# A change to a kernel

A Trainium2 kernel in raw Bass. Each change is traced through the code before it is run; then its result is given, and at the end why.

## The inputs

From the reference program:

~~~python
D_MODEL = 2048
BATCH = 1
SEQ = 512
DEPTH = 2
DEC_BATCH = 8
DEC_SEQ = 1
PAST_LEN = 4096
PAGE_SIZE = 128
HEAD_DIM = 128
H_HG = 4
H_ML = 6
H_RT = 6
W_HG = H_HG * HEAD_DIM
W_ML = H_ML * HEAD_DIM
W_RT = H_RT * HEAD_DIM
D_MIX = W_HG + W_ML + W_RT
CONV_W = 4
HG_CHUNK = 16
CHUNK = 64
ROPE_BASE = 10000.0
EPS = 1e-6
COL_SIZES = (W_HG, W_HG, W_HG,
             W_ML, W_ML, W_ML, H_ML, H_ML,
             W_RT, W_RT, W_RT,
             D_MIX)
N_IN = sum(COL_SIZES)
kernel_name = 'hymba_hgrn2_mlstm_retnet_step'
_drawn_inputs = setup_inputs
def setup_inputs(seed: int = 0) -> dict:
    key = jax.random.key(seed)
    ks = jax.random.split(key, 24)
    def nrm(k, shape, s):
        return s * jax.random.normal(k, shape, dtype=jnp.float32)
    return {
        'x_prompt': nrm(ks[0], (BATCH, SEQ, D_MODEL), 1.0),
        'x_sample': nrm(ks[1], (DEC_BATCH, DEC_SEQ, D_MODEL), 1.0),
        'state_hgrn': nrm(ks[2], (DEPTH, DEC_BATCH, H_HG, HEAD_DIM, HEAD_DIM), 0.5),
        'state_mlstm_C': nrm(ks[3], (DEPTH, DEC_BATCH, H_ML, HEAD_DIM, HEAD_DIM), 0.5),
        'state_mlstm_n': nrm(ks[4], (DEPTH, DEC_BATCH, H_ML, HEAD_DIM), 0.5),
        'state_mlstm_m': nrm(ks[5], (DEPTH, DEC_BATCH, H_ML), 1.0),
        'state_mlstm_conv': nrm(ks[6], (DEPTH, DEC_BATCH, CONV_W - 1, 2 * W_ML), 1.0),
        'state_ret': nrm(ks[7], (DEPTH, DEC_BATCH, H_RT, HEAD_DIM, HEAD_DIM), 0.5),
        'c_prompt': nrm(ks[8], (BATCH, D_MODEL), 1.0),
        'c_sample': nrm(ks[9], (DEC_BATCH, D_MODEL), 1.0),
        'g_norm': 1.0 + nrm(ks[10], (DEPTH, D_MODEL), 0.02),
        'w_ada': nrm(ks[11], (DEPTH, D_MODEL, 3 * D_MODEL), 0.5 * D_MODEL ** -0.5),
        'b_ada': nrm(ks[12], (DEPTH, 3 * D_MODEL), 0.02),
        'w_in': nrm(ks[13], (DEPTH, D_MODEL, N_IN), D_MODEL ** -0.5),
        'hgrn_lb': nrm(ks[14], (DEPTH, W_HG), 1.0),
        'mlstm_conv_w': nrm(ks[15], (DEPTH, CONV_W, 2 * W_ML), CONV_W ** -0.5),
        'mlstm_conv_b': nrm(ks[16], (DEPTH, 2 * W_ML), 0.02),
        'mlstm_b_i': nrm(ks[17], (DEPTH, H_ML), 0.1),
        'mlstm_b_f': jnp.linspace(3.0, 6.0, H_ML, dtype=jnp.float32)[None, :] + nrm(ks[18], (DEPTH, H_ML), 0.1),
        'mlstm_skip': 1.0 + nrm(ks[19], (DEPTH, W_ML), 0.02),
        'w_gn': 1.0 + nrm(ks[20], (DEPTH, D_MIX), 0.02),
        'w_out': nrm(ks[21], (DEPTH, D_MIX, D_MODEL), D_MIX ** -0.5),
        'g_final': 1.0 + nrm(ks[22], (D_MODEL,), 0.02),
    }
def setup_inputs(seed=0):
    import zlib
    import numpy as np
    out = dict(_drawn_inputs(seed))
    spreads = {}
    factors = {'mlstm_skip': 8.0, 'w_gn': 8.0, 'g_final': 2.826}
    for name, (base, spread) in spreads.items():
        noise = np.random.default_rng([zlib.crc32(name.encode()), seed]).standard_normal(out[name].shape)
        drawn = base * np.exp(spread * noise) if base else spread * noise
        out[name] = __import__('jax').numpy.asarray(drawn.astype(out[name].dtype))
    for name, factor in factors.items():
        out[name] = (out[name] * factor).astype(out[name].dtype)
    return out
~~~

## The kernel

This version passes the check below. Parts that the changes do not touch are left out, as marked.

~~~python
from contextlib import ExitStack
import numpy as np
import concourse.bass as bass
from concourse import mybir
F32 = mybir.dt.float32
F32R = mybir.dt.float32r
U8 = mybir.dt.uint8
ALU = mybir.AluOpType
ACT = mybir.ActivationFunctionType
P = 128
DEPTH, D, T, NS, HD = 2, 2048, 512, 8, 128
KB = D // P
TOK = T + NS
HALF = TOK // 2
CH = 128
NC = T // CH
H_HG, H_ML, H_RT = 4, 6, 6
NH = H_HG + H_ML + H_RT
W_HG, W_ML, W_RT = H_HG * HD, H_ML * HD, H_RT * HD
# ... lines 20 to 29 left out
LEVELS = 7
# ... lines 31 to 37 left out
LOW_CUT = 4
# ... lines 39 to 43 left out
N_PRM = R_LB + DEPTH * H_HG
N_BIAS = 3 * KB + KB
# ... lines 46 to 55 stand in the diff
    i = np.arange(128)
    c = np.zeros((128, N_CST), f)
    c[:, C_ID:C_ID + 128] = np.eye(128)
    for m in range(64):
        c[m + 64, C_ROT + m] = -1.0
        c[m, C_ROT + m + 64] = 1.0
    c[:, C_NEG:C_NEG + 128] = np.where(i[None, :] >= i[:, None], 0.0, -1e30)
    lm = np.zeros((128, LEVELS * 128), f)
    for v in range(LEVELS):
        h = 64 >> v
        same = i[:, None] // (2 * h) == i[None, :] // (2 * h)
        lm[:, 128 * v:128 * v + 128] = same & (i[:, None] // h % 2 == 0) & (i[None, :] // h % 2 == 1)
    inv = (f(10000.0) ** (-np.arange(64, dtype=f) / f(64))).astype(f)
    pos = np.concatenate([np.arange(T, dtype=f), np.full(NS, PAST, f)])
    ang = (pos[None, :] * inv[:, None]).astype(f)
    ang = np.concatenate([ang, ang], 0)
    for j in range(4):
# ... lines 73 to 78 stand in the diff
        hc[h, :, HC_D:HC_D + 128] = np.where(i[None, :] >= i[:, None], np.exp(lg * np.maximum(i[None, :] - i[:, None], 0)), 0)
        hc[h, :, HC_IN:HC_IN + T] = np.exp(lg * (np.arange(T) % CH + 1.0))[None, :]
# ... lines 81 to 94 stand in the diff
            return ctx.enter_context(nc.sbuf_tensor(name, list(shape), dt))
        def sem(name):
            return ctx.enter_context(nc.semaphore(name))
        pj = ctx.enter_context(nc.psum_tensor("pj", [P, 4, 512], F32))
        mx = ctx.enter_context(nc.psum_tensor("mx", [P, 4, 512], F32))
        cst = sb("cst", P, N_CST)
# ... lines 101 to 112 left out
        t1, t2, t3, t4 = (sb(n, P, TOK) for n in ("t1", "t2", "t3", "t4"))
        lev = sb("lev", P, LEVELS, T)
# ... lines 115 to 117 left out
        kt = t2[:, 0:T].rearrange("p (c t) -> p c t", c=NC)
        vt = v[:, 0:NC * (HD + 1)].rearrange("p (c t) -> p c t", c=NC)
        ho = k[:, 0:T].rearrange("p (c t) -> p c t", c=NC)
        st = sb("st", P, NC, HD + 1)
        ss = sb("ss", P, NS, HD)
        ct = sb("ct", P, HD)
        big = lev[:, 4:6, :].rearrange("p a b -> p (a b)")
# ... lines 125 to 137 stand in the diff
        rstd = sb("rstd", P, NC + 1)
        prm = sb("prm", P, N_PRM)
# ... lines 140 to 144 left out
        mod = sb("mod", P, 3 * KB, 9)
# ... lines 146 to 154 stand in the diff
        m6 = sb("m6", H_ML, NS)
        hos = sw
        y_kept = nc.dram_tensor("y_kept", [DEPTH, P, KB * TOK], F32, kind="Internal").ap()
        def y_tile(n):
# ... lines 159 to 164 stand in the diff
        ada_in = [sem(f"ada_in{j}") for j in range(RAW)]
        ada_used = sem("ada_used")
        adb_in = [sem(f"adb_in{j}") for j in range(ADA_SLOTS)]
        raw_in = [sem(f"raw_in{j}") for j in range(2)]
        hi_done, lo_done = sem("hi_done"), sem("lo_done")
        tile_done = sem("tile_done")
        y_saved = sem("y_saved")
        y_in = [sem(f"y_in{j}") for j in range(4)]
        o_hi, o_lo = sem("o_hi"), sem("o_lo")
        xt_ready, xt_taken = sem("xt_ready"), sem("xt_taken")
        silu_c, sct_ready, sct_taken = sem("silu_c"), sem("sct_ready"), sem("sct_taken")
        init_done, c_exp, lb_diff, lb_ln = sem("init_done"), sem("c_exp"), sem("lb_diff"), sem("lb_ln")
        prm_tr, prm_taken = sem("prm_tr"), sem("prm_taken")
        ada_taken, ada_sum, mod_ready = sem("ada_taken"), sem("ada_sum"), sem("mod_ready")
        ms_ready, rs_made = sem("ms_ready"), sem("rs_made")
        sq_ready, sq_used, rs_ready = sem("sq_ready"), sem("sq_used"), sem("rs_ready")
        h_hi, hn_ready, h_ready, hs_ready = sem("h_hi"), sem("hn_ready"), sem("h_ready"), sem("hs_ready")
        taken = sem("taken")
        out_added = sem("out_added")
        head_done = sem("head_done")
        ps = {n: sem("p_" + n) for n in ("rot_q", "rot_k", "score", "tr", "u", "outer", "o", "os", "back", "cback",
                                         "conv", "bcast", "ostr")}
        vs = {n: sem("v_" + n) for n in ("qk", "a", "chain", "ss", "ho", "blk", "lev", "pred", "lf", "b",
                                         "conv_q", "conv_k", "ls", "lsz", "r", "qd", "osc", "nrow", "kw", "d1", "var")}
        as_ = {n: sem("a_" + n) for n in ("vt", "kt", "sr", "l1", "l2", "kk", "eb", "lev", "cvc",
                                          "cvo", "dt", "lg", "silu", "lgz", "z", "ct", "rs")}
        gsem = {n: sem("g_" + n) for n in ("proj", "a1", "v1", "a2", "tr", "col", "v2")}
        state_in, aux_in, stored = sem("state_in"), sem("aux_in"), sem("stored")
        fin_n, fin_t, fin_e, out_st = sem("fin_n"), sem("fin_t"), sem("fin_e"), sem("out_st")
# ... lines 194 to 219 left out
        def _(e):
# ... lines 221 to 232 left out
            for l in range(DEPTH):
# ... lines 234 to 281 left out
                for which, (count, base, kind, cols) in enumerate(GROUPS):
# ... lines 283 to 289 left out
                    def head(i, n0, nxt):
                        src, dst = state[kind]
# ... lines 292 to 296 left out
                        e.wait_ge(stored, (i * per + n0) * 16)
# ... lines 298 to 300 left out
                        e.dma_start(ss[:], src[l, :, bass.ds(i, 1)].rearrange("b h k v -> k (b h) v")).then_inc(state_in, 16)
                        if kind == "rt":
                            if isinstance(i, int) and i == 0:
# ... lines 304 to 314 stand in the diff
                            e.wait_ge(as_["cvo"], n + 1)
                            held(e)
                            for j in range(2):
                                cs = bass.ds(i * HD + j * W_ML, HD)
                                e.dma_start(conv_p[l, 0, :, cs], cvo[0:PAD, j, :]).then_inc(stored, 16)
                                e.dma_start(conv_s[l, :, PAD - 1, cs], cvo[PAD:PAD + NS, j, :]).then_inc(stored, 16)
                        e.wait_ge(vs["ss"], g + 1)
                        held(e)
                        e.dma_start(dst[l, :, bass.ds(i, 1)].rearrange("b h k v -> k (b h) v"), ss[:]).then_inc(stored, 16)
# ... lines 324 to 330 stand in the diff
                            held(e)
                            e.dma_start(c_p[l, 0, bass.ds(i, 1)].rearrange("h v k -> (h v) k"), ct[:]).then_inc(stored, 16)
                        else:
                            e.wait_ge(vs["chain"], g + 1)
                            held(e)
                            out = hg_p if kind == "hg" else rt_p
                            e.dma_start(out[l, 0, bass.ds(i, 1)].rearrange("h k v -> (h k) v"),
                                        st[:, NC - 1, 0:HD]).then_inc(stored, 16)
# ... lines 339 to 381 left out
        def _(e):
            def low(t, par):
                e.wait_ge(hi_done, t + 1)
                w = raw[:, 2 * par:2 * par + 2, :].rearrange("p a b -> p (a b)")
                for c in range(LOW_CUT):
                    cs = slice(c * KB * P // LOW_CUT, (c + 1) * KB * P // LOW_CUT)
# ... lines 388 to 403 left out
        def _(e):
            def quarter(par, part, ready=None, l=0):
# ... lines 406 to 412 left out
                                            start=(kb == 0 and m == 0), stop=(kb == KB - 1 and m == 2))
# ... lines 414 to 419 stand in the diff
                last = tr(mx[:, 2, kb * 9:kb * 9 + 9], crow[:, kb * P:(kb + 1) * P], 9)
# ... lines 421 to 440 left out
            for l in range(DEPTH):
# ... lines 442 to 501 left out
                for count, base, kind, _cols in GROUPS:
                    if kind == "ml":
# ... lines 504 to 514 left out
                        for what in range(3):
                            for c in range(NC):
# ... lines 517 to 523 stand in the diff
                                 lev[0:H_ML, 5, 64:64 + H_ML * NS], start=True, stop=True).then_inc(gsem["tr"], 1)
                        e.wait_ge(gsem["col"], l + 1)
                    def head(i, last_head):
# ... lines 527 to 529 left out
                        def sample_rows():
# ... lines 531 to 537 stand in the diff
                            for c in range(NC):
                                tr(mx[:, 1, c * HD:(c + 1) * HD], v[:, c * CH:(c + 1) * CH], P)
# ... lines 540 to 563 left out
                        def rot(j):
                            def run():
                                e.wait_ge(taken, ht(g, j))
                                src = (x0, x1)[j]
# ... lines 568 to 572 left out
                        def level_scores(vs_range):
                            def run():
                                for lv in vs_range:
# ... lines 576 to 582 left out
                                    for c in range(NC):
                                        cs = slice(c * CH, (c + 1) * CH)
# ... lines 585 to 590 left out
                                    last.then_inc(ps["score"], 1)
                            return run
                        def states_u():
                            e.wait_ge(vs["a"], g + 1)
                            e.wait_ge(vs["blk"], g + 1)
                            e.wait_ge(as_["vt"], g + 1)
                            e.wait_ge(as_["kt"], g + 1)
# ... lines 598 to 634 stand in the diff
                                e.wait_ge(as_["ct"], n + 1)
# ... lines 636 to 647 stand in the diff
                        def ml_conv():
# ... lines 649 to 651 left out
                            last.then_inc(ps["conv"], 1)
# ... lines 653 to 716 left out
        def _(e):
            def act(out, in_, func, **kw):
                return e.activation(out, in_, func, **kw)
# ... lines 720 to 747 left out
            for l in range(DEPTH):
# ... lines 749 to 767 left out
                for kb in range(KB):
                    e.wait_ge(hn_ready, l * KB + kb + 1)
                    act(hh[:, kb, 0:T], (t1, t2)[kb % 2][:, 0:T], ACT.Identity, bias=mod[:, kb, 0:1]).then_inc(h_hi, 1)
                for count, base, kind, _cols in GROUPS:
                    if kind == "ml":
# ... lines 773 to 781 left out
                        act(t3[0:H_ML, :], t3[0:H_ML, :], ACT.Exp, scale=-1.0)
# ... lines 783 to 789 stand in the diff
                        act(g8[:, 0:2, :], g8[:, 4:6, :], ACT.Exp)
                        act(g8[:, 2, :], g8[:, 3, :], ACT.Exp, scale=-1.0).then_inc(gsem["a2"], 1)
                    def head(i, last_head):
# ... lines 793 to 802 left out
                        def rows(scaled):
                            e.wait_ge(ps["tr"], g + 1)
                            act(vt[:, :, 0:HD], mx[:, 1, :].rearrange("p (c d) -> p c d", c=NC), ACT.Copy).then_inc(as_["vt"], 1)
                            if scaled == "ml":
                                e.wait_ge(vs["r"], n + 1)
                                for c in range(NC):
                                    last = act(kt[:, c, :], mx[:, 2, c * HD:(c + 1) * HD], ACT.Copy, scale=sm[:, 4 + c:5 + c])
                            else:
# ... lines 811 to 817 stand in the diff
                            act(dst, dst, ACT.Exp, scale=-1.0)
                            e.drain()
                            return act(dst, dst, ACT.Ln, bias=1.0)
                        def silu(dst, src, name, count):
                            e.wait_ge(vs[name], n + 1)
                            log1p_exp(dst, src).then_inc(as_["lg"], 1)
                            e.wait_ge(vs["ls"], count)
                            act(dst, dst, ACT.Exp).then_inc(as_["silu"], 1)
# ... lines 826 to 911 left out
        def _(e):
            def tt(out, a_, b_, op):
                return e.tensor_tensor(out, a_, b_, op)
            def ts(out, a_, s1, s2, op0, op1=None):
                return e.tensor_scalar(out, a_, s1, s2, op0, op1) if op1 is not None else e.tensor_scalar(out, a_, s1, None, op0)
            def stt(out, a_, s, b_, op0, op1):
                return e.scalar_tensor_tensor(out=out, in0=a_, scalar=s, in1=b_, op0=op0, op1=op1)
            def bc(ap, axis, n):
                return ap.unsqueeze(axis).broadcast_to([*ap.shape[:axis], n, *ap.shape[axis:]])
            def absolute(out, a_):
                return stt(out, a_, -1.0, a_, ALU.mult, ALU.max)
            def chunk_sums(out, a_, r):
                for c in range(NC):
                    cs = slice(c * CH, (c + 1) * CH)
                    e.tensor_tensor_scan(out[:, cs], ones[r, :], a_[:, cs], 0.0, ALU.mult, ALU.add)
            M, A_, S_, MAX, MIN = ALU.mult, ALU.add, ALU.subtract, ALU.max, ALU.min
            e.memset(sct[:], 0.0)
            e.memset(x0[:, 0:PAD], 0.0)
# ... lines 930 to 935 stand in the diff
            ts(e_row, e_row, 1.0, None, A_)
# ... lines 937 to 948 left out
            for l in range(DEPTH):
# ... lines 950 to 989 left out
                for count, base, kind, _cols in GROUPS:
                    if kind == "ml":
# ... lines 992 to 1007 left out
                        tt(g8[:, 4, :], g8[:, 6, :], g8[:, 3, :], S_)
                        tt(g8[:, 5, :], ig[:, T:TOK], g8[:, 3, :], S_)
# ... lines 1010 to 1016 stand in the diff
                        e.tensor_copy(lev[G, 4, :], m_)
# ... lines 1018 to 1023 left out
                        e.drain().then_inc(gsem["v2"], 1)
                        e.wait_ge(gsem["tr"], l + 1)
# ... lines 1026 to 1033 stand in the diff
                        g = i + (l * NH + base)
                        n = i + l * count
                        def log_sigmoid(dst, src, name):
                            stt(dst, src, 0.0, dst, MIN, S_)
                            e.drain().then_inc(vs[name], 1)
# ... lines 1039 to 1046 stand in the diff
                            for b in range(2):
                                tt(t1[:, b * HALF:(b + 1) * HALF], mx[:, 2 * j + b, 0:HALF],
# ... lines 1049 to 1052 left out
                        def conv(j, dst, name):
                            src = (x0, x1)[j]
# ... lines 1055 to 1065 left out
                        if kind == "rt":
# ... lines 1067 to 1074 left out
                            e.wait_ge(ps["score"], scorec(l, kind, i, 1))
# ... lines 1076 to 1078 left out
                        elif kind == "ml":
# ... lines 1080 to 1083 left out
                            for j in range(2):
                                e.tensor_copy(sm[:, 56 + j:57 + j], prm[:, bass.ds(i + (R_CB + j * H_ML), 1)])
                            gh = gcol[:, bass.ds(i, 1)].rearrange("p h w c -> p (h w) c")
# ... lines 1087 to 1093 stand in the diff
                               bc(sm[:, 0:4], 2, CH), A_)
                            e.tensor_copy(lev[:, 2, :], mx[:, 1, :])
# ... lines 1096 to 1118 left out
                        else:
# ... lines 1120 to 1142 left out
                            for lv in range(LEVELS):
                                x = 64 >> lv
                                nb = T // (2 * x)
                                src = t2[:, 0:T].rearrange("p (n y) -> p n y", y=2 * x)
# ... lines 1147 to 1156 left out
                            for lv in range(LEVELS):
# ... lines 1158 to 1164 left out
                                e.drain().then_inc(vs["lev"], 1)
                            for lv in range(-1, LEVELS):
                                e.wait_ge(ps["score"], scorec(l, kind, i, lv + 2))
# ... lines 1168 to 1170 left out
                                else:
                                    held(e)
                                    mk = lmask[:, 128 * lv:128 * lv + 128]
                                    e.copy_predicated(a, bc(mk, 1, NC), bank)
                                e.drain().then_inc(vs["pred"], 1)
# ... lines 1176 to 1200 stand in the diff
                                stt(st[:, c, 0:w], st[:, c - 1, 0:w], sm[:, 16 + c:17 + c], uc, M, A_)
                            e.drain()
                        e.drain().then_inc(vs["chain"], 1)
# ... lines 1204 to 1219 stand in the diff
                            tt(den, den, sm[:, 12:16], MAX)
# ... lines 1221 to 1264 stand in the diff
                                e.drain()
                                tt(var, var, mean, A_)
                                e.drain()
                            ts(var, var, EPS, None, A_)
# ... lines 1269 to 1276 stand in the diff
                                ts(hc_, hc_, bag[r, c, 0:1], rstd[r, c:c + 1], S_, M)
                        e.drain().then_inc(vs["ho"], 1)
                        e.wait_ge(as_["z"], g + 1)
                        tt(z, z, t4[:], M)
# ... lines 1281 to 1297 stand in the diff
                    e.wait_ge(tile_done, l * TILES + 4 * NH + n + 1)
# ... lines 1299 to 1308 left out
            for kb in range(KB):
                stt(o[:, kb, :], o[:, kb, :], bia[:, 3 * KB + kb:3 * KB + kb + 1], t3[:], M, M).then_inc(fin_n, 1)
_IN = ["x_prompt", "x_sample", "state_hgrn", "state_mlstm_C", "state_mlstm_n", "state_mlstm_m", "state_mlstm_conv",
# ... lines 1312 to 1317 left out
def kernel(**inputs):
    import concourse.bacc as bacc
# ... lines 1320 to 1326 stand in the diff
    for i, shape in enumerate(_OUT):
# ... lines 1328 to 1331 left out
~~~

## The check

Each version is built for the chip and then run in the instruction-level simulator with its race detector on. The run must end, and the outputs must be finite and agree with the reference within bounds. A version can fail by a data race, a semaphore race, a deadlock, NaN or inf, wrong values, a read of memory that it has not written, or a refusal by the build. The simulator fills memory that was never written with NaN and refuses most reads of bytes that still belong to an earlier tile. The race detector takes semaphore waits and drains, with what follows from them, as order. Queue order serves between TensorE's matmuls and transposes, except in the row-tile case below; on another engine it does not order a compute instruction's write after an earlier compute instruction's read, whatever the distance. It also counts as data races, when nothing orders them, two engines on one PSUM bank and 32-partition quadrant, reads included; two matmuls from different row tiles of one tiling mode into one bank and quadrant; and two Pool instructions in which different Q7 cores both read or both write the same 16 partitions, the cores being counted from each operand's start partition. A wait on an engine's compute instruction covers its earlier compute instructions. Most reads of SBUF or PSUM bytes last written under another tensor's name are refused, padding included.

## Change 1, to the kernel above

~~~diff
--- before.py
+++ after.py
@@ -46,10 +46,12 @@
 C_ID, C_ROT, C_NEG = 0, 128, 256
 C_SUM = 384
 C_ONE = C_SUM + 9
-N_CST = C_ONE + 128
+C_PAIR = C_ONE + 128
+N_CST = C_PAIR + 2
 HC_D, HC_IN, HC_ST, HC_CD, HC_G = 0, 128, 640, 641, 645
 N_HC = 653
-STORES = {"hg": 2, "ml": 8, "rt": 2}
+GR = 98
+STORES = {"hg": 2, "ml": 9, "rt": 2}
 STORES_PER_LAYER = 3 + sum(n * STORES[t] for n, t in ((H_HG, "hg"), (H_ML, "ml"), (H_RT, "rt")))
 def constants():
     f = np.float32
@@ -73,6 +75,9 @@
         for s in range(9):
             c[32 * j + s, C_SUM + s] = 1.0
     c[:, C_ONE:C_ONE + 128] = 1.0
+    for j in range(4):
+        for s in range(2):
+            c[32 * j + s, C_PAIR + s] = 1.0
     hc = np.zeros((H_RT, 128, N_HC), f)
     for h in range(H_RT):
         lg = np.log1p(-(2.0 ** (-5.0 - h)))
@@ -81,14 +86,11 @@
         hc[h, :, HC_ST] = np.exp(lg * (CH - 1.0 - i))
         hc[h, :, HC_CD:HC_CD + NC] = np.exp(lg * CH)
         hc[h, :, HC_G:HC_G + NS] = np.exp(lg)
-    sel = np.zeros((H_ML, H_ML, HD), f)
-    for h in range(H_ML):
-        sel[h, h] = 1.0
     rp = np.concatenate([np.cos(ang), np.sin(ang)], 1).astype(f)
-    return c, hc, rp, sel, lm
+    return c, hc, rp, lm
 def program(nc, x_prompt, x_sample, st_hg, st_c, st_n, st_m, st_conv, st_rt, c_prompt, c_sample, g_norm,
             w_ada, b_ada, w_in, hgrn_lb, conv_w, conv_b, b_i, b_f, skip, w_gn, w_out, g_final,
-            cst_d, hc_d, rope_d, sel_d, lm_d,
+            cst_d, hc_d, rope_d, lm_d,
             y_p, y_s, hg_p, c_p, n_p, m_p, conv_p, rt_p, hg_s, c_s, n_s, m_s, conv_s, rt_s):
     with ExitStack() as ctx:
         def sb(name, *shape, dt=F32):
@@ -125,13 +127,12 @@
         r6 = lev[0:H_ML, LEVELS - 1, :]
         levf = lev[:].rearrange("p a b -> p (a b)")
         hc, rope_t = levf[:, 0:N_HC], levf[:, N_HC:N_HC + 2 * TOK]
-        selh = sb("selh", H_ML, HD)
         cvr = sb("cvr", NS * PAD, 2, HD)
         cvc = sb("cvc", P, 2, NS * PAD)
         cvo = sb("cvo", PAD + NS, 2, HD)
-        nr = sb("nr", NS, HD)
-        sr = sb("sr", NS, 3, HD)
-        sw = sb("sw", NS, HD)
+        nr = sb("nr", P, HD)
+        sr = sb("sr", P, 3, HD)
+        sw = sb("sw", P, HD)
         sm = sb("sm", P, 64)
         bst = sb("bst", P, NC + 1, 6)
         bag = sb("bag", P, NC + 1, 2)
@@ -146,9 +147,9 @@
         ag = sb("ag", P, KB, 9)
         gw = sb("gw", P, KB, 2 * H_ML)
         gb = sb("gb", P, 2)
-        iw6 = sb("iw6", H_ML, T)
+        iw6 = lev[32:32 + H_ML, LEVELS - 1, :]
         gcol = sb("gcol", P, H_ML, 4, NC)
-        gs = sb("gs", NS, H_ML, 3)
+        gs = sb("gs", P, H_ML, 3)
         gsb = sb("gsb", P, H_ML, NS)
         g8 = sb("g8", H_ML, 12, NS)
         g4 = sb("g4", H_ML, 4, NC)
@@ -159,6 +160,7 @@
             return (t1, t2, t3, t4)[n % 4]
         ident = cst[:, C_ID:C_ID + 128]
         ones = cst[:, C_ONE:C_ONE + 128]
+        pair = cst[0:GR, C_PAIR:C_PAIR + 2]
         ssum = cst[:, C_SUM:C_SUM + 9]
         spare = sem("spare")
         const_in, x_in, prm_in, gates_in = sem("const_in"), sem("x_in"), sem("prm_in"), sem("gates_in")
@@ -304,11 +306,11 @@
                                 e.dma_start(rope_t, rope_d).then_inc(aux_in, 16)
                             e.dma_start(hc, hc_d[bass.ds(i, 1)].rearrange("h p n -> (h p) n")).then_inc(aux_in, 16)
                         if kind == "ml":
-                            e.dma_start(selh[:], sel_d[bass.ds(i, 1)].rearrange("h p n -> (h p) n")).then_inc(aux_in, 16)
                             for j in range(2):
                                 e.dma_start(cvr[:, j, :], st_conv[l, :, :, bass.ds(i * HD + j * W_ML, HD)]
                                             .rearrange("b r d -> (b r) d")).then_inc(aux_in, 16)
-                            e.dma_start(nr[:], st_n[l, :, bass.ds(i, 1)].rearrange("b h d -> (b h) d")).then_inc(aux_in, 16)
+                            for s in range(2):
+                                e.dma_start(nr[s:GR:32, :], st_n[l, s::2, i, :]).then_inc(aux_in, 16)
                         for j in range(2):
                             load(t + 4 + j, j, nxt(j))
                         if kind == "ml":
@@ -324,7 +326,8 @@
                         if kind == "ml":
                             e.wait_ge(vs["nrow"], n + 1)
                             held(e)
-                            e.dma_start(n_s[l, :, bass.ds(i, 1)].rearrange("b h d -> (b h) d"), nr[:]).then_inc(stored, 16)
+                            for s in range(2):
+                                e.dma_start(n_s[l, s::2, i, :], nr[s:GR:32, :]).then_inc(stored, 16)
                             e.dma_start(n_p[l, 0, bass.ds(i, 1)].rearrange("h d -> d h"), st[:, NC - 1, HD:HD + 1],
                                         allow_slow_non_contiguous=True).then_inc(stored, 16)
                             e.wait_ge(as_["ct"], n + 1)
@@ -414,6 +417,8 @@
                 return last
             def tr(out, src, n):
                 return e.transpose(out, src, cst[0:n, C_ID:C_ID + n])
+            def turn(out, src, n):
+                return e.matmul(out, src, cst[0:n, C_ID:C_ID + n], start=True, stop=True)
             e.wait_ge(const_in, 32)
             e.wait_ge(silu_c, 1)
             for kb in range(KB):
@@ -517,7 +522,8 @@
                                 tr(mx[:, 1, (what * NC + c) * 8:(what * NC + c) * 8 + H_ML],
                                    lev[0:H_ML, 2 + what, c * CH:(c + 1) * CH], H_ML)
                         for what in range(3):
-                            tr(mx[0:NS, 2, what * 8:what * 8 + H_ML], g8[:, what, :], H_ML)
+                            for j in range(4):
+                                turn(mx[32 * j:32 * j + 2, 2, what * 8:what * 8 + H_ML], g8[:, what, 2 * j:2 * j + 2], H_ML)
                         e.matmul(mx[:, 3, 0:H_ML * NC], cst[0:H_ML, C_ONE:C_ONE + 128], lev[0:H_ML, 5, 0:H_ML * NC],
                                  start=True, stop=True)
                         e.matmul(mx[:, 3, 64:64 + H_ML * NS], cst[0:H_ML, C_ONE:C_ONE + 128],
@@ -531,7 +537,9 @@
                             e.wait_ge(vs["qk"], g + 1)
                             for j, src in enumerate((x1 if kind == "hg" else q, k, v)):
                                 s0 = PAD + T if (kind == "hg" and j == 0) else T
-                                last = tr(mx[0:NS, 3, j * HD:(j + 1) * HD], src[:, s0:s0 + NS], P)
+                                for s in range(4):
+                                    last = turn(mx[32 * s:32 * s + 2, 3, j * HD:(j + 1) * HD],
+                                                src[:, s0 + 2 * s:s0 + 2 * s + 2], P)
                             return last
                         def v_rows():
                             e.wait_ge(taken, ht(g, 2))
@@ -598,37 +606,39 @@
                             e.wait_ge(as_["sr"], g + 1)
                             w = HD + 1 if kind == "ml" else HD
                             for c in range(NC):
-                                last = e.matmul(mx[:, c // 2, (c % 2) * 129:(c % 2) * 129 + w], kt[:, c, :], vt[:, c, 0:w],
-                                                start=True, stop=True)
+                                last = e.matmul(mx[:, c, 0:w], kt[:, c, :], vt[:, c, 0:w], start=True, stop=True)
                             last.then_inc(ps["u"], 1)
-                            lhs = sw[:] if kind == "ml" else sr[:, 1, :]
-                            for b in range(2):
-                                last = e.matmul(mx[:, 2 + b, :], lhs, big[0:NS, b * 512:(b + 1) * 512], start=True, stop=True)
+                            lhs = sw if kind == "ml" else sr[:, 1, :]
+                            for j in range(4):
+                                r = slice(32 * j, 32 * j + 2)
+                                last = e.matmul(mx[:, j, 256:512], lhs[r, :], big[r, 0:256], start=True, stop=True)
                             last.then_inc(ps["outer"], 1)
                         def outputs():
                             e.wait_ge(vs["chain"], g + 1)
                             w = HD + 1 if kind == "ml" else HD
                             for c in range(NC):
-                                out = mx[:, c // 2, (c % 2) * 129:(c % 2) * 129 + w]
+                                out = mx[:, c, 0:w]
                                 last = e.matmul(out, a[:, c, :], vt[:, c, 0:w], start=True, stop=(c == 0))
                                 if c:
                                     last = e.matmul(out, qd[:, c * CH:(c + 1) * CH], st[:, c - 1, 0:w], start=False, stop=True)
                             last.then_inc(ps["o"], 1)
                             e.wait_ge(vs["ss"], g + 1)
                             if kind == "ml":
-                                for b in range(2):
-                                    last = e.matmul(mx[:, 2 + b, :], cst[0:NS, C_ONE:C_ONE + 128],
-                                                    lev[0:NS, b, :], start=True, stop=True)
+                                for j in range(4):
+                                    r = slice(32 * j, 32 * j + 2)
+                                    last = e.matmul(mx[:, j, 256:512], ones[r, :], lev[r, 0, 0:256], start=True, stop=True)
                             else:
                                 qs = x1[:, PAD + T:PAD + TOK] if kind == "hg" else q[:, T:TOK]
-                                for b in range(2):
-                                    last = e.matmul(mx[0:NS, 2 + b, :], qs,
-                                                    ss[:, 4 * b:4 * b + 4, :].rearrange("p s v -> p (s v)"),
+                                for j in range(4):
+                                    last = e.matmul(mx[32 * j:32 * j + 2, 3, 256:512], qs[:, 2 * j:2 * j + 2],
+                                                    ss[:, 2 * j:2 * j + 2, :].rearrange("p s v -> p (s v)"),
                                                     start=True, stop=True)
                             last.then_inc(ps["os"], 1)
                         def ml_os():
                             e.wait_ge(vs["osc"], n + 1)
-                            tr(mx[0:NS, 2, 0:HD], sm[:, 40:48], P).then_inc(ps["ostr"], 1)
+                            for j in range(4):
+                                last = turn(mx[32 * j:32 * j + 2, 2, 0:HD], sm[:, 40 + 2 * j:42 + 2 * j], P)
+                            last.then_inc(ps["ostr"], 1)
                             tr(mx[:, 3, 128:256], st[:, NC - 1, 0:HD], P).then_inc(ps["cback"], 1)
                         def back():
                             if kind == "ml":
@@ -636,12 +646,13 @@
                             e.wait_ge(vs["ho"], g + 1)
                             for c in range(NC):
                                 tr(mx[:, 2, c * CH:(c + 1) * CH], ho[:, c, :], P)
-                            tr(mx[:, 3, 0:NS], hos[:], NS).then_inc(ps["back"], 1)
+                            tr(mx[:, 3, 0:GR], hos[0:GR, :], GR).then_inc(ps["back"], 1)
                         def ml_first():
                             e.wait_ge(head_done, g + 1)
                             e.wait_ge(aux_in, auxc(l, kind, i))
-                            e.matmul(mx[:, 0, :], selh[:], r6, start=True, stop=True)
-                            e.matmul(mx[:, 1, :], selh[:], iw6[:], start=True, stop=True)
+                            for j, row in enumerate((r6, iw6)):
+                                e.matmul(mx[:, j, :], cst[32 * j:32 * j + H_ML, C_ID + 32 * j + i:C_ID + 32 * j + i + 1]
+                                         .broadcast_to([H_ML, P]), row, start=True, stop=True)
                             for j in range(2):
                                 last = tr(mx[:, 3, 24 * j:24 * j + 24], cvr[:, j, :], NS * PAD)
                             last.then_inc(ps["bcast"], 1)
@@ -783,7 +794,7 @@
                         e.drain()
                         act(t3[0:H_ML, :], t3[0:H_ML, :], ACT.Ln, bias=1.0).then_inc(gsem["a1"], 1)
                         e.wait_ge(gsem["v1"], l + 1)
-                        act(iw6[:], iw6[:], ACT.Exp)
+                        act(iw6, iw6, ACT.Exp)
                         act(lev[0:H_ML, 3, :], lev[0:H_ML, 3, :], ACT.Exp)
                         act(lev[0:H_ML, 4, :], lev[0:H_ML, 4, :], ACT.Exp, scale=-1.0)
                         act(g4[:, 2, :], g4[:, 2, :], ACT.Exp)
@@ -811,7 +822,7 @@
                                 last = act(kt, mx[:, 2, :].rearrange("p (c d) -> p c d", c=NC), ACT.Copy,
                                            scale=hc[:, HC_ST:HC_ST + 1] if scaled == "rt" else 1.0)
                             last.then_inc(as_["kt"], 1)
-                            act(sr[:], mx[0:NS, 3, 0:3 * HD].rearrange("p (j d) -> p j d", j=3), ACT.Copy).then_inc(as_["sr"], 1)
+                            act(sr[0:GR], mx[0:GR, 3, 0:3 * HD].rearrange("p (j d) -> p j d", j=3), ACT.Copy).then_inc(as_["sr"], 1)
                         def log1p_exp(dst, src):
                             act(dst, src, ACT.Abs)
                             e.drain()
@@ -930,6 +941,9 @@
             e.memset(x1[:, 0:PAD], 0.0)
             e.memset(g4[:], 0.0)
             e.memset(bag[:], 1.0)
+            e.memset(gs[:], 1.0)
+            e.memset(nr[:], 0.0)
+            e.memset(mx[:], 0.0)
             e.drain().then_inc(init_done, 1)
             e.sem_inc(head_done, 1)
             e.wait_ge(c_exp, 1)
@@ -1010,7 +1024,7 @@
                         e.tensor_copy(g4[:, 1, :], r6[:, CH - 1:T:CH])
                         e.drain()
                         tt(g4[:, 2, :], g4[:, 1, :], g4[:, 0, :], A_)
-                        tt(iw6[:].rearrange("p (c t) -> p c t", c=NC), r6.rearrange("p (c t) -> p c t", c=NC),
+                        tt(iw6.rearrange("p (c t) -> p c t", c=NC), r6.rearrange("p (c t) -> p c t", c=NC),
                            bc(g4[:, 0, :], 2, CH), A_)
                         tt(lev[G, 3, :].rearrange("p (c t) -> p c t", c=NC), u6.rearrange("p (c t) -> p c t", c=NC),
                            bc(g4[:, 1, :], 2, CH), A_)
@@ -1026,8 +1040,10 @@
                         e.tensor_copy(gcol[:, :, 0:3, :].rearrange("p h w c -> p w c h"),
                                       mx[:, 1, 0:96].rearrange("p (w c x) -> p w c x", w=3, x=8)[:, :, :, 0:H_ML])
                         e.tensor_copy(gcol[:, :, 3, :], mx[:, 3, 0:H_ML * NC].rearrange("p (h c) -> p h c", c=NC))
-                        e.tensor_copy(gs[:].rearrange("p h w -> p w h"),
-                                      mx[0:NS, 2, 0:24].rearrange("p (w x) -> p w x", x=8)[:, :, 0:H_ML])
+                        for j in range(4):
+                            r = slice(32 * j, 32 * j + 2)
+                            e.tensor_copy(gs[r].rearrange("p h w -> p w h"),
+                                          mx[r, 2, 0:24].rearrange("p (w x) -> p w x", x=8)[:, :, 0:H_ML])
                         e.tensor_copy(gsb[:], mx[:, 3, 64:64 + H_ML * NS].rearrange("p (h s) -> p h s", s=NS))
                         e.drain().then_inc(gsem["col"], 1)
                     for i in range(0, count):
@@ -1039,8 +1055,7 @@
                         def gain():
                             e.tensor_copy(sm[:, 32:33], prm[:, bass.ds(i + (R_GN + base), 1)])
                         def blocks(src, dst):
-                            tt(dst.rearrange("p (s d) -> p s d", s=NS), bc(src, 1, NS),
-                               bc(cst[0:NS, C_ID:C_ID + NS], 2, HD), M)
+                            tt(dst.rearrange("p (s d) -> p s d", s=2), bc(src, 1, 2), bc(pair, 2, HD), M)
                         def rope(j, dst):
                             e.wait_ge(ps[("rot_q", "rot_k")[j]], n + 1)
                             tt(dst[:], (x0, x1)[j][:, PAD:PAD + TOK], rope_t[:, 0:TOK], M)
@@ -1087,7 +1102,7 @@
                             e.tensor_copy(sm[:, 0:8].rearrange("p (w c) -> p w c", w=2), gh[:, 0:2, :])
                             e.tensor_copy(sm[:, 12:20].rearrange("p (w c) -> p w c", w=2), gh[:, 2:4, :])
                             e.tensor_copy(sm[:, 24:32], gsb[:, bass.ds(i, 1)].rearrange("p h s -> p (h s)"))
-                            e.tensor_copy(sm[0:NS, 60:63], gs[:, bass.ds(i, 1)].rearrange("p h w -> p (h w)"))
+                            e.tensor_copy(sm[0:GR, 60:63], gs[0:GR, bass.ds(i, 1)].rearrange("p h w -> p (h w)"))
                             e.drain()
                             e.wait_ge(ps["bcast"], n + 1)
                             tt(dt[:].rearrange("p (c t) -> p c t", c=NC), mx[:, 0, :].rearrange("p (c t) -> p c t", c=NC),
@@ -1176,25 +1191,25 @@
                             e.drain().then_inc(vs["a"], 1)
                         e.wait_ge(as_["sr"], g + 1)
                         if kind == "ml":
-                            ts(sw[:], sr[:, 1, :], sm[0:NS, 61:62], None, M)
+                            ts(sw[0:GR], sr[0:GR, 1, :], sm[0:GR, 61:62], None, M)
                             e.drain()
                             e.wait_ge(aux_in, auxc(l, kind, i))
-                            stt(nr[:], nr[:], sm[0:NS, 60:61], sw[:], M, A_)
+                            stt(nr[0:GR], nr[0:GR], sm[0:GR, 60:61], sw[0:GR], M, A_)
                             e.drain().then_inc(vs["nrow"], 1)
-                            e.tensor_tensor_reduce(out=t3[0:NS, 0:HD], in0=nr[:], in1=sr[:, 0, :], scale=1.0, scalar=0.0,
-                                                   op0=M, op1=A_, accum_out=sm[0:NS, 63:64])
-                            ts(sw[:], sr[:, 2, :], sm[0:NS, 61:62], None, M)
+                            e.tensor_tensor_reduce(out=t3[0:GR, 0:HD], in0=nr[0:GR], in1=sr[0:GR, 0, :], scale=1.0, scalar=0.0,
+                                                   op0=M, op1=A_, accum_out=sm[0:GR, 63:64])
+                            ts(sw[0:GR], sr[0:GR, 2, :], sm[0:GR, 61:62], None, M)
                             e.memset(vt[:, :, HD:HD + 1], 1.0)
-                            blocks(sr[:, 1, :], big[0:NS, :])
-                            blocks(sr[:, 0, :], lev[0:NS, 0:2, :].rearrange("p a b -> p (a b)"))
+                            blocks(sr[0:GR, 1, :], big[0:GR, 0:256])
+                            blocks(sr[0:GR, 0, :], lev[0:GR, 0, 0:256])
                         else:
-                            blocks(sr[:, 2, :], big[0:NS, :])
+                            blocks(sr[0:GR, 2, :], big[0:GR, 0:256])
                         e.drain().then_inc(vs["blk"], 1)
                         e.wait_ge(state_in, (g + 1) * 16)
                         e.wait_ge(ps["u"], g + 1)
                         w = HD + 1 if kind == "ml" else HD
                         for c in range(NC):
-                            uc = mx[:, c // 2, (c % 2) * 129:(c % 2) * 129 + w]
+                            uc = mx[:, c, 0:w]
                             if c == 0:
                                 e.tensor_copy(st[:, 0, 0:w], uc)
                             else:
@@ -1204,16 +1219,13 @@
                         tt(ss[:], ss[:], bc(sm[:, 24:32], 2, HD), M)
                         e.drain()
                         e.wait_ge(ps["outer"], g + 1)
-                        tt(ss[:].rearrange("p s v -> p (s v)"), ss[:].rearrange("p s v -> p (s v)"),
-                           mx[:, 2:4, :].rearrange("p b n -> p (b n)"), A_)
+                        ss4 = ss[:].rearrange("p (j s) v -> p j (s v)", s=2)
+                        tt(ss4, ss4, mx[:, 0:4, 256:512], A_)
                         e.drain().then_inc(vs["ss"], 1)
                         e.wait_ge(ps["o"], g + 1)
-                        ov = mx[:, 0:2, 0:258].rearrange("p b (c d) -> p b c d", c=2)
-                        hv = ho.rearrange("p (b c) d -> p b c d", b=2)
                         if kind == "ml":
                             den = sm[:, 34:38]
-                            den4 = den.rearrange("p (b c) -> p b c", b=2)
-                            e.tensor_copy(den4, ov[:, :, :, HD])
+                            e.tensor_copy(den, mx[:, 0:NC, HD])
                             e.drain()
                             absolute(den, den)
                             e.drain()
@@ -1221,44 +1233,41 @@
                             e.drain()
                             e.reciprocal(den, den)
                             e.drain()
-                            tt(hv, ov[:, :, :, 0:HD], den4.unsqueeze(3).broadcast_to([P, 2, 2, HD]), M)
+                            tt(ho, mx[:, 0:NC, 0:HD], bc(den, 2, HD), M)
                         else:
-                            e.tensor_copy(hv, ov[:, :, :, 0:HD])
+                            e.tensor_copy(ho, mx[:, 0:NC, 0:HD])
                         e.drain()
                         e.wait_ge(ps["os"], g + 1)
                         if kind == "ml":
-                            qb = mx[:, 2:4, :].rearrange("p b n -> p (b n)")
-                            tt(big, ss[:].rearrange("p s v -> p (s v)"), qb, M)
+                            tt(big.rearrange("p (j n) -> p j n", j=4), ss4, mx[:, 0:4, 256:512], M)
                             e.drain()
                             e.reduce_sum(sm[:, 40:48], big.rearrange("p (s d) -> p s d", s=NS), axis=mybir.AxisListType.X)
-                            absolute(sm[0:NS, 63:64], sm[0:NS, 63:64])
+                            absolute(sm[0:GR, 63:64], sm[0:GR, 63:64])
                             e.drain().then_inc(vs["osc"], 1)
                             e.wait_ge(as_["lgz"], g + 1)
                             log_sigmoid(t4[:], z, "lsz")
-                            tt(sm[0:NS, 63:64], sm[0:NS, 63:64], sm[0:NS, 62:63], MAX)
-                            e.drain()
-                            e.reciprocal(sm[0:NS, 63:64], sm[0:NS, 63:64])
+                            tt(sm[0:GR, 63:64], sm[0:GR, 63:64], sm[0:GR, 62:63], MAX)
+                            e.drain()
+                            e.reciprocal(sm[0:GR, 63:64], sm[0:GR, 63:64])
                             e.drain()
                             e.wait_ge(ps["ostr"], n + 1)
-                            ts(hos[:], mx[0:NS, 2, 0:HD], sm[0:NS, 63:64], None, M)
+                            ts(hos[0:GR], mx[0:GR, 2, 0:HD], sm[0:GR, 63:64], None, M)
                         else:
-                            tt(big[0:NS, :].rearrange("p (s d) -> p s d", s=NS),
-                               mx[0:NS, 2:4, :].rearrange("p b (s d) -> p (b s) d", d=HD),
-                               bc(cst[0:NS, C_ID:C_ID + NS], 2, HD), M)
+                            tt(big[0:GR, 0:256].rearrange("p (s d) -> p s d", s=2),
+                               mx[0:GR, 3, 256:512].rearrange("p (s d) -> p s d", s=2), bc(pair, 2, HD), M)
                             e.wait_ge(as_["lgz"], g + 1)
                             log_sigmoid(t4[:], z, "lsz")
-                            e.reduce_sum(hos[:], big[0:NS, :].rearrange("p (s d) -> p d s", s=NS),
-                                         axis=mybir.AxisListType.X)
+                            tt(hos[0:GR], big[0:GR, 0:HD], big[0:GR, HD:2 * HD], A_)
                         e.drain()
                         for c in range(NC + 1):
-                            r = slice(0, P if c < NC else NS)
-                            e.bn_stats(bst[r, c, :], ho[:, c, :] if c < NC else hos[:])
+                            r = slice(0, P if c < NC else GR)
+                            e.bn_stats(bst[r, c, :], ho[:, c, :] if c < NC else hos[0:GR])
                         e.drain()
                         for c in range(NC + 1):
-                            r = slice(0, P if c < NC else NS)
+                            r = slice(0, P if c < NC else GR)
                             e.bn_aggr(bag[r, c, :], bst[r, c, :])
                         e.drain()
-                        for r, cs in ((slice(0, P), slice(0, NC)), (slice(0, NS), slice(NC, NC + 1))):
+                        for r, cs in ((slice(0, P), slice(0, NC)), (slice(0, GR), slice(NC, NC + 1))):
                             mean, var = bag[r, cs, 0], bag[r, cs, 1]
                             if kind == "hg":
                                 tt(mean, mean, mean, M)
@@ -1269,8 +1278,8 @@
                         e.drain().then_inc(vs["var"], 1)
                         e.wait_ge(as_["rs"], g + 1)
                         for c in range(NC + 1):
-                            r = slice(0, P if c < NC else NS)
-                            hc_ = ho[:, c, :] if c < NC else hos[:]
+                            r = slice(0, P if c < NC else GR)
+                            hc_ = ho[:, c, :] if c < NC else hos[0:GR]
                             if kind == "hg":
                                 ts(hc_, hc_, rstd[r, c:c + 1], None, M)
                             else:
@@ -1281,17 +1290,20 @@
                         e.drain()
                         e.wait_ge(ps["back"], g + 1)
                         dst = o[:, bass.ds(i + base, 1), :].rearrange("p h t -> p (h t)")
+                        def by_pair(ap):
+                            return ap.rearrange("p (j s) -> p j s", s=2)
+                        ho_s = mx[:, 3, 0:P].rearrange("p (j x) -> p j x", x=32)[:, :, 0:2]
                         if kind == "ml":
                             e.wait_ge(as_["ct"], n + 1)
                             ts(t2[:], q[:], sm[:, 33:34], None, M)
                             e.drain()
                             stt(t2[:, 0:T], mx[:, 2, :], sm[:, 32:33], t2[:, 0:T], M, A_)
-                            stt(t2[:, T:TOK], mx[:, 3, 0:NS], sm[:, 32:33], t2[:, T:TOK], M, A_)
+                            stt(by_pair(t2[:, T:TOK]), ho_s, sm[:, 32:33], by_pair(t2[:, T:TOK]), M, A_)
                             e.drain()
                             tt(dst, t2[:], z, M)
                         else:
                             stt(dst[:, 0:T], mx[:, 2, :], sm[:, 32:33], z[:, 0:T], M, M)
-                            stt(dst[:, T:TOK], mx[:, 3, 0:NS], sm[:, 32:33], z[:, T:TOK], M, M)
+                            stt(by_pair(dst[:, T:TOK]), ho_s, sm[:, 32:33], by_pair(z[:, T:TOK]), M, M)
                         e.drain().then_inc(head_done, 1)
                 for n in range(KB):
                     e.wait_ge(y_in[n % 4], (l * (KB // 4) + n // 4 + 1) * 16)
@@ -1320,7 +1332,7 @@
     from concourse.bass_utils import run_bass_kernel_spmd as run
     nc = bacc.Bacc("TRN2", target_bir_lowering=False, num_devices=1)
     arrays, args = {}, []
-    given = [(n, np.ascontiguousarray(inputs[n])) for n in _IN] + list(zip(("cst", "hc", "rope", "sel", "lm"), constants()))
+    given = [(n, np.ascontiguousarray(inputs[n])) for n in _IN] + list(zip(("cst", "hc", "rope", "lm"), constants()))
     for name, arr in given:
         arrays["in_" + name] = arr
         args.append(nc.dram_tensor("in_" + name, arr.shape, mybir.dt.from_np(arr.dtype), kind="ExternalInput").ap())
~~~

### Trace

1. The diff in order, without judgement.
 - Constants: `C_PAIR` (2 columns) joins `cst`; `GR = 98`; `STORES["ml"]` 8→9; `sel` and its argument go.
 - Buffers: `nr`, `sr`, `sw`, `gs` grow to 128 partitions; `selh` goes; `iw6` becomes `lev[32:38, 6, :]`.
 - DMA: the `selh` load goes; `nr` loads and stores become two, on partitions `s:GR:32`.
 - TensorE gates and rows: `turn` matmuls write partitions 32j..32j+1 of `mx`, banks 2 and 3.
 - `states_u`: u moves from banks 0-1 to banks 0-3 columns 0:w; outer products move from banks 2-3 to banks 0-3 columns 256:512.
 - `outputs`: o in banks 0-3 columns 0:w; os in banks 0-3 (ml) or bank 3 (hg, rt), columns 256:512.
 - `ml_os`, `back`, `ml_first`: paired rows, `GR`-row transpose, broadcast identity column as weights.
 - ScalarE: `iw6` and `sr[0:GR]`.
 - VectorE: memsets of `gs`, `nr`, `mx`; paired views from `gs` to the `dst` writes.

2. Constants and counts. An ml head stores 4 (conv) + 1 (`ss`) + 2 (`nr`) + 1 (`n_p`) + 1 (`c_p`) = 9, which matches `STORES`. Auxiliary loads were 1 + 2 + 1 = 4 and are now 2 + 2 = 4, so a formula counting 4 needs no edit. Both counts close.

3. `nr[s:GR:32, :]`: for s = 0 the partitions are 0, 32, 64, 96; for s = 1 they are 1, 33, 65, 97. `st_n[l, s::2, i, :]` gives samples s, s+2, s+4, s+6, four rows. Sample 2j+s therefore sits on partition 32j+s, the place where `turn(mx[32*s:32*s+2, ...], src[:, s0+2*s:...])` puts it. The store uses the same pairs. Closed.

4. Are the rows between pairs finite? `sr[0:GR]` copies `mx[0:GR, 3, 0:384]`, of which `turn` writes 8 rows. `e.memset(mx[:], 0.0)`, `e.memset(nr[:], 0.0)` and `e.memset(gs[:], 1.0)` give the gap rows values under their own names. Later contents there are earlier matmul results. `blocks` multiplies by `pair`, zero in the gap rows, and the outer matmul reads only `r = slice(32*j, 32*j+2)`. Nothing unwritten is seen here.
 Whether TensorE's first `mx` write, after `e.wait_ge(silu_c, 1)`, follows the memset depends on left-out lines.

5. Operand legality. Matmul row tiles start at 0, 32, 64, 96, and output partitions likewise, which the Trainium skill's tensor-engine page allows. In `ml_first`, j = 1 takes `cst[32:38, ...]` against `iw6` at partitions 32:38, so the start partitions agree; the selected column C_ID+32+i picks row 32+i. `tt(iw6..., r6..., bc(g4...))` has both SBUF inputs starting at partition 0. `tt(ss4, ss4, mx[:, 0:4, 256:512], A_)` has one PSUM input. No refusal is visible; whether `i` is always a plain integer on the other engines is in left-out lines.

6. Row tiles. Outer matmul j uses row tile 32j and bank j alone, so no two of the four outer matmuls share a bank. In hg/rt os, K is 128 and the four outputs are in different quadrants of bank 3. Closed for these matmuls by `mx[:, j, 256:512]` and `mx[32*j:32*j+2, 3, 256:512]`. Accumulation: each u and each outer is one `start=True` matmul; each o chain in bank c (`a`, then `qd`) ends before an os matmul clears that bank. Sums are sound.

7. Does the evacuation of u meet the outer products? First head, hg, g = 0. TensorE issues u for c = 0..3 into `mx[:, c, 0:128]`; the last carries `.then_inc(ps["u"], 1)`. With no wait between, it then issues
 `last = e.matmul(mx[:, j, 256:512], lhs[r, :], big[r, 0:256], ...)` for j = 0..3, and only its last increments `ps["outer"]`.
 VectorE does `e.wait_ge(ps["u"], g + 1)` and then reads `uc = mx[:, c, 0:w]` for c = 0..3. `e.wait_ge(ps["outer"], g + 1)` comes only after the chain and the scaling of `ss`.
 At `ps["u"]` = 1 the outer matmuls are still to be written. The wait covers u and earlier matmuls only. Bank 0 is read by `e.tensor_copy(st[:, 0, 0:w], uc)` while matmul j = 0 may write bank 0, all four quadrants.

8. Can disjoint columns save it? The PSUM page of the Trainium skill says that a TensorE write and a VectorE read collide when they touch the same bank × quadrant, different addresses included. The check counts the same. Columns 0:128 and 256:512 are in one 2 KiB bank (512 fp32). They do collide. Before the change u lay in banks 0-1 and outer in banks 2-3, so the early `ps["u"]` wait was harmless; the new layout has removed that separation without altering the waits.

9. Could another semaphore order outer before the read? TensorE waits `vs["blk"]`, `as_["vt"]`, `as_["kt"]`, `as_["sr"]` before u, all earlier events. VectorE's remaining wait there is `state_in`, a DMA. Neither shows the outer matmuls finished. In the other direction, TensorE waits on nothing from the u reads before outer. The pair is unordered on any schedule.

10. The remaining places, briefly. `e.drain().then_inc(vs["chain"], 1)` lets TensorE write o into banks 0-3, while VectorE goes on to `tt(ss4, ss4, mx[:, 0:4, 256:512], A_)` on the same banks: a second pair without order. After `vs["ss"]`, the os matmuls write bank 3 (hg, rt) or banks 0-3 (ml) while VectorE, having waited only `ps["o"]`, copies `mx[:, 0:NC, 0:HD]`: a third.

11. `back`: `tr(mx[:, 3, 0:GR], hos[0:GR, :], GR)` writes 98 columns, and `ho_s` picks columns 32j+{0,1}, matching `by_pair` samples 2j+s. `iw6` shares level 6 of `lev` with `r6` on other partitions; `hc` and `rope_t` end at column 653 + 1040 = 1693, below level 6 at 3072. Both close.

12. Weighing. Indices, counts and sums of the new layout hold, and no refusal shows in the printed operands. The fault met in the first head is u's evacuation against outer products in the same banks, with no ordering wait; two more of the same kind follow it. The chip would raise a collision, and the detector should report it before any value is compared. The forecast is a data race on a PSUM bank.

Verdict before the run: it fails with a data race (chance of passing: 4 in 100).

### Result

The version failed with a data race.

~~~text
PsumBankConflict: PSUM bank conflict (core 0): DVE READ(mx) and the earlier PE WRITE(mx) both use PSUM bank 4, partitions 0-31, and nothing orders them: the earlier instruction is PE instruction #787 and engine DVE is only synchronized with PE instructions through #786.
Prior Instruction I-3570 :  PE Matmult out=[dt.float32@mx_set+256:[[2048, 128], [1, 256]]] in=[dt.float32@lev_set+2048:[[3584, 2], [1, 256]], dt.float32@sr_set+128:[[384, 2], [1, 128]]] start_tensor_calc=True stop_tensor_calc=True tile_size=(32, 128) tile_position=(0, 0) 
Current Instruction I-24989 : DVE TensorCopy wait:S[p_u]>=1 out=[dt.float32@st_set:[[516, 128], [1, 128]]] in=[dt.float32@mx_set:[[2048, 128], [1, 128]]] 
~~~

## Trying a fix

Step 7 found this: PE #787 is the first outer matmul, row tile (0, 0), `mx+256`; DVE's `st` copy, held at `p_u>=1`, knows PE only through #786. Step 10's two pairs need curing too. Moved waits keep the layout.

~~~diff
--- before.py
+++ after.py
@@ -616,4 +616,5 @@
                         def outputs():
                             e.wait_ge(vs["chain"], g + 1)
+                            e.wait_ge(vs["ss"], g + 1)
                             w = HD + 1 if kind == "ml" else HD
                             for c in range(NC):
@@ -623,5 +624,4 @@
                                     last = e.matmul(out, qd[:, c * CH:(c + 1) * CH], st[:, c - 1, 0:w], start=False, stop=True)
                             last.then_inc(ps["o"], 1)
-                            e.wait_ge(vs["ss"], g + 1)
                             if kind == "ml":
                                 for j in range(4):
@@ -1208,4 +1208,5 @@
                         e.wait_ge(state_in, (g + 1) * 16)
                         e.wait_ge(ps["u"], g + 1)
+                        e.wait_ge(ps["outer"], g + 1)
                         w = HD + 1 if kind == "ml" else HD
                         for c in range(NC):
@@ -1219,9 +1220,9 @@
                         tt(ss[:], ss[:], bc(sm[:, 24:32], 2, HD), M)
                         e.drain()
-                        e.wait_ge(ps["outer"], g + 1)
                         ss4 = ss[:].rearrange("p (j s) v -> p j (s v)", s=2)
                         tt(ss4, ss4, mx[:, 0:4, 256:512], A_)
                         e.drain().then_inc(vs["ss"], 1)
                         e.wait_ge(ps["o"], g + 1)
+                        e.wait_ge(ps["os"], g + 1)
                         if kind == "ml":
                             den = sm[:, 34:38]
@@ -1238,5 +1239,4 @@
                             e.tensor_copy(ho, mx[:, 0:NC, 0:HD])
                         e.drain()
-                        e.wait_ge(ps["os"], g + 1)
                         if kind == "ml":
                             tt(big.rearrange("p (j n) -> p j n", j=4), ss4, mx[:, 0:4, 256:512], M)
~~~

VectorE now reads u only after the outer products, TensorE writes o only after `ss` is updated, and VectorE reads o only after os. Each moved wait looks back at work that needs nothing later, so the printed order has no deadlock. Semaphore counts stay. What remains is risk the first fault hid: the gap rows, `iw6` in level 6 of `lev` beside left-out ml lines, and numeric agreement. A pass is the likelier outcome. Chance of passing: 82 in 100.

The patched version passed the check.

The patched version passed, which confirms that the three moved waits together suffice; none was tested alone, and nothing was run on a chip. The patch cures the fault and keeps the layout. It gives up three overlaps that the old layout permitted: the chain over u with the outer products, the `ss` update with the o matmuls, and the `ho` copy with os. The waits for `vs["chain"]` in `outputs` and for `ps["u"]` and `ps["o"]` on VectorE are now implied by the later ones.

## Why change 1 failed

The deciding rule is bank and 32-partition quadrant, not address: the PSUM page of the Trainium skill states it and the check counts it. In the old kernel the early increment of `ps["u"]` was safe, because u used banks 0-1 of `mx` and the outer products banks 2-3; o and os were parted in the same way.

A chip can be harmed: that page says that colliding accesses raise `PSUM_COLLISION` and that reads mostly return wrong data. That the two would overlap in time on a chip was not run.

The trace in hindsight. The forecast before the run was right. Steps 7 and 8 decided it, and both hold. The failing run stopped before it could reach the two further pairs of step 10, so no message confirms them; the patched version orders both by its moved waits. Step 4's doubt about the `mx` memset and step 5's about `i` rested on left-out lines. The patched version leaves those lines as they were and passed, so neither was a fault under the check. The auxiliary formula that step 2 assumed to count 4 is also left out, and it too was left as it was.

To carry over. When a PSUM layout change puts two matmul groups into the same bank and quadrant, even in different columns, check each read or write of it by another engine against every matmul writing there: either that engine waits for the matmul to finish, or the matmul waits for that engine's access to finish.
